# A change to a kernel

A Trainium2 kernel in raw Bass. Each change is traced through the code before it is run; then its result is given, and at the end why.

## The inputs

From the reference program:

~~~python
D_MODEL = 1024
BATCH = 1
SEQ = 256
DEPTH = 1
GRID_W = 64
CTX_LEN = 256
HG_HEADS = 4
HG_DK = 128
HG_DV = 128
GLA_HEADS = 4
GLA_DK = 64
GLA_DV = 128
GLA_GATE_RANK = 16
GLA_GATE_NORM = 16.0
HG_KW = HG_HEADS * HG_DK
HG_VW = HG_HEADS * HG_DV
GLA_KW = GLA_HEADS * GLA_DK
GLA_VW = GLA_HEADS * GLA_DV
D_MIX = HG_VW + GLA_VW
CHUNK = 64
PEER_HEADS = 8
PEER_NKEYS = 128
PEER_EXPERTS = PEER_NKEYS * PEER_NKEYS
PEER_DQ = 256
PEER_TOPK = 16
PEER_BLOCK = 128
ALPHA = (2.0 * DEPTH) ** 0.25
BETA = (8.0 * DEPTH) ** -0.25
EPS = 1e-6
LB_FLOOR = 1e-30
IN_SPLITS = (HG_KW, HG_KW, HG_KW, HG_VW, HG_VW, GLA_KW, GLA_KW, GLA_VW, GLA_VW, GLA_GATE_RANK, GLA_GATE_RANK)
D_IN = sum(IN_SPLITS)
IN_SPLIT_POINTS = [int(p) for p in np.cumsum(IN_SPLITS)[:-1]]
DEPTH_2 = 2
Q_BLOCK = 128
D_MIX_2 = D_MODEL
LRU_WIDTH = D_MIX_2 // 2
LRU_BLOCKS = 8
LRU_BLOCK_W = LRU_WIDTH // LRU_BLOCKS
CONV_W = 4
RG_C = 8.0
ATTN_WIDTH = D_MIX_2 - LRU_WIDTH
DIFF_HEADS = 4
DIFF_DH = DIFF_VDIM // 2
def setup_inputs(seed=0):
    out = dict(first_inputs(seed))
    for name, value in second_inputs(seed + 1).items():
        if name != "x":
            out[name + "_2"] = value
    return out
def setup_inputs(seed=0):
    import zlib
    import numpy as np
    out = dict(_drawn_inputs(seed))
    spreads = {}
    factors = {'ctx': 3.005,
     'c_ctx': 3.117,
     'b_ada': 3.127,
     'b_gk': 8.0,
     'hg_norm': 8.0,
     'gla_norm': 8.0,
     'ln1_g_2': 3.965,
     'ln2_g_2': 2.983,
     'gate_a_b_2': 8.0,
     'gate_x_b_2': 8.0,
     'lam_q1_2': 8.0,
     'lam_k1_2': 4.793,
     'lam_k2_2': 3.232,
     'subln_g_2': 8.0,
     'final_g_2': 2.889}
    for name, (base, spread) in spreads.items():
        noise = np.random.default_rng([zlib.crc32(name.encode()), seed]).standard_normal(out[name].shape)
        drawn = base * np.exp(spread * noise) if base else spread * noise
        out[name] = __import__('jax').numpy.asarray(drawn.astype(out[name].dtype))
    for name, factor in factors.items():
        out[name] = (out[name] * factor).astype(out[name].dtype)
    return out
~~~

## The kernel

This version passes the check below. Parts that the changes do not touch are left out, as marked.

~~~python
import math
from contextlib import ExitStack
import numpy as np
import concourse.bass as bass
from concourse import mybir
F32 = mybir.dt.float32
F32R = mybir.dt.float32r
I32 = mybir.dt.int32
U32 = mybir.dt.uint32
BF16 = mybir.dt.bfloat16
ALU = mybir.AluOpType
ACT = mybir.ActivationFunctionType
AX = mybir.AxisListType
P = 128
D = 1024
C = D // P
N = 256
NC = 256
L = N + NC
U = 4
# ... lines 21 to 40 left out
EXPERTS = 8
# ... lines 42 to 54 left out
    at, out = 0, {}
# ... lines 56 to 62 left out
    def __init__(self, sem):
        self.sem = sem
        self.base = 0
    def at(self, k):
        return self.base + k
    def passed(self, k):
        self.base += k
class Steps:
    def __init__(self, eng, count, start=0):
        self.eng, self.count, self.k, self.start = eng, count, 0, start
# ... lines 73 to 76 left out
class Core:
    def __init__(self, nc, ctx):
        self.nc, self.ctx = nc, ctx
# ... lines 80 to 82 left out
        self.bank = [ctx.enter_context(nc.psum_tensor(f"bank{i}", [P, 512], F32)) for i in range(8)]
        self.slot = [ctx.enter_context(nc.sbuf_tensor(f"slot{u}", [P, C, P], F32)) for u in range(U)]
        self.landed = [self.count(f"tile_landed_{u}") for u in range(U)]
        self.tiles_used = self.count("tiles_used")
        self.bank_free = self.count("bank_free")
        self.pair_free = self.count("pair_free")
    def sb(self, ctx, name, shape, dt=F32):
        return ctx.enter_context(self.nc.sbuf_tensor(name, shape, dt))
    def count(self, name):
        if name not in self.counts:
            self.counts[name] = self.spare.pop() if self.spare else Count(self.ctx.enter_context(self.nc.semaphore(name)))
        return self.counts[name]
# ... lines 95 to 98 left out
        for count, k in reached:
# ... lines 100 to 105 left out
    def load_tile(self, sp, u, tile):
        sp.dma_start(self.slot[u][:].rearrange("p c m -> p (c m)"), tile).then_inc(self.landed[u].sem, 16)
def project(core, tiles, T, products, evacuate, next_tiles):
    nc = core.nc
    used, free = core.tiles_used, core.bank_free
# ... lines 111 to 141 left out
    def __init__(self, core, ctx, name, source, n):
        self.source = source
        self.high, self.low = (core.sb(ctx, f"{name}_{part}", [P, C, n], F32R) for part in ("high", "low"))
        self.made = False
class Halver:
    def __init__(self, core, ctx, name, places=None):
        self.core = core
        if places is None:
            places = tuple(core.sb(ctx, f"{name}_tile_{part}", [P, 2, C, P], F32R) for part in ("high", "low"))
        self.tile_hi, self.tile_lo = places
        self.hi_ready, self.lo_ready, self.hi_used, self.moving_split, self.low_split = (
            core.count(n) for n in ("tile_high_ready", "tile_low_ready", "tile_high_used", "moving_high", "moving_low"))
# ... lines 154 to 156 left out
    def high(self, act, place, i):
        core, u = self.core, place % U
        act.wait_ge(core.landed[u].sem, core.landed[u].at(16 * (place // U + 1)) + i * 16)
        act.wait_ge(self.hi_used.sem, self.hi_used.at(place + 1) + i * 4)
        act.wait_ge(self.lo_ready.sem, self.lo_ready.at(place + 1) + i * 4)
        core.nc.scalar.activation(self.tile_hi[:, place % 2], core.slot[u][:], ACT.Copy).then_inc(self.hi_ready.sem, 1)
    def lower(self, dve, place, i):
        core, slot = self.core, self.core.slot[place % U]
        if not isinstance(i, int) or place + 4 * i >= 2:
            dve.wait_ge(core.tiles_used.sem, core.tiles_used.at(place - 1) + i * 4)
# ... lines 167 to 183 stand in the diff
        self.core.load_tile(sp, place % U, tile)
    def split_high(self, act, split):
        for c in range(C):
            self.core.nc.scalar.activation(split.high[:, c, :], split.source[:, c, :], ACT.Copy).then_inc(self.moving_split.sem, 1)
# ... lines 188 to 192 left out
    def passed(self, tiles, split_moving):
        self.hi_ready.passed(tiles)
        self.hi_used.passed(tiles + 2)
        self.lo_ready.passed(tiles + 2)
        self.moving_split.passed(C if split_moving else 0)
        self.low_split.passed(C if split_moving else 0)
def project_split(core, halver, tiles, T, split, lo, n, evacuate, next_tiles):
    used, free = core.tiles_used, core.bank_free
    rounds = T // U
    fresh = not split.made
    split.made = True
    cut = lambda t: (lambda c: t[:, c, lo:lo + n])
    with core.nc.Block() as block:
# ... lines 206 to 223 left out
        def _(pe):
            if fresh:
                pe.wait_ge(halver.low_split.sem, halver.low_split.at(C))
# ... lines 227 to 233 stand in the diff
                dve.wait_ge(used.sem, used.at(u + 1) + i * U)
                evacuate(dve, t, u).then_inc(free.sem, 1)
# ... lines 236 to 262 left out
    mean_ready, centred, squared = core.count("mean_ready"), core.count("centred"), core.count("squared")
    var_ready, std_ready = core.count("var_ready"), core.count("std_ready")
    scaled, shifted, own = core.count("scaled"), core.count("shifted"), core.count("norm_vector_steps")
    mean, var, std, rstd = core.bank[4], core.bank[5], work[:, 0], work[:, 1]
# ... lines 267 to 318 left out
    shifted.passed(sum(C for g in groups if g[3] is not None))
def kernel_program(nc, a):
    with ExitStack() as ctx:
        core = Core(nc, ctx)
        vec = core.sb(ctx, "vec", [P, NVEC])
        const = core.sb(ctx, "const", [P, 4, P])
        core.avg = core.sb(ctx, "avg", [P, P])
        core.avg_head = core.sb(ctx, "avg_head", [P, P])
        core.zeros = core.sb(ctx, "zeros", [P, P])
        core.vcols = lambda name: vec[:, COLS[name][0]:COLS[name][0] + COLS[name][1]]
        core.col = lambda name, j: vec[:, COLS[name][0] + j:COLS[name][0] + j + 1]
        core.ident = const[:, 0, :]
        core.rot = const[:, 1, :]
        core.iota = const[:, 2, :]
        core.before = const[:, 3, :]
        core.x1 = core.sb(ctx, "x1", [P, C, N])
        core.mod = core.sb(ctx, "mod", [P, 48, 2])
        core.mod2 = core.sb(ctx, "mod2", [P, DEPTH_2 * 48, 1])
        core.c2s = core.sb(ctx, "c2s", [P, C, 1])
        core.gain = core.sb(ctx, "gain", [P, DEPTH_2, 2, C])
        core.rate = core.sb(ctx, "lru_rate", [P, DEPTH_2, 2, 4])
        first_mixer(core, a, vec, const)
        retrieval(core, a)
        core.h = core.sb(ctx, "h", [P, C, N])
# ... lines 343 to 351 left out
def front(core, ctx, a, vec, const):
# ... lines 353 to 356 left out
    high, low, tile_hi, tile_lo = 0, 16, 32, 40
    Z, LA, ZT, K, Q, H, LAT, MASK, ACC, SMALL = 48, 72, 96, 114, 138, 144, 160, 168, 172, 176
    V = tile_hi
    def at(name, kb, shape, dt=F32):
        return nc.alloc_sbuf_tensor_at(name, shape, dt, offset=arena + int(kb * KB))
# ... lines 362 to 379 left out
    RING = 12
# ... lines 381 to 402 left out
    mix = core.x1
    b = z
    TILES = [0, 1, 2, 3, 4, 5, 6, 7, 8, 9, 10, 11, 12, 13, 14, 15] + [*range(24, 32)] + [*range(16, 24)]
    T = len(TILES)
    HALVED = 12
# ... lines 408 to 413 left out
    pair = lambda t: (t if t < 4 else t + 2)
    S = core.count
# ... lines 416 to 422 left out
    silued, mean_ready, centred, squared, var_ready, std_ready, rooted, normal, column, modded = (S(n) for n in (
        "vector_silu", "mean_ready", "centred", "squared", "var_ready", "std_ready", "opening_root", "normalised", "mod_columns_made", "mod_added"))
    turned = S("h_by_columns_made")
    h_made, h_high, h_low = S("h_made"), S("moving_high"), S("moving_low")
    hi_ready, lo_ready, hi_used, used, emptied = (S(n) for n in (
        "front_tile_high", "front_tile_low", "front_high_used", "front_tiles_used", "front_tiles_emptied"))
# ... lines 429 to 432 left out
    g_abs, g_exp, g_soft, g_ls, g_diff, g_gap, keyed, g_low, e_exp, e_log, la_made, landed_g = (S(n) for n in (
        "gate_abs", "gate_exp", "softplus_ready", "log_sigmoid_ready", "key_log_ready", "gate_excess_abs", "keys_ready", "gate_clamped",
        "gate_excess_exp", "excess_ready", "la_made", "gla_scaled"))
# ... lines 436 to 441 left out
    q_decay, q_ready, o_made, o_squared, o_rooted, o_recip, o_normed, o_turned, mixed, sg_made = (S(n) for n in (
        "query_decay", "queries_decayed", "mixer_outputs_made", "head_squared", "head_root", "head_reciprocal", "head_normed_done", "head_turned",
        "head_mixed", "head_gates"))
# ... lines 445 to 1136 left out
    def __init__(self, core, ctx_sb, name, x, out, gain, shift, banks):
        self.core, self.x, self.out, self.gain, self.shift = core, x, out, gain, shift
        self.mean, self.var = (b[:, 0:N] for b in banks)
        self.xc, self.sq = ctx_sb(f"{name}_centred", [P, C, N]), ctx_sb(f"{name}_squares", [P, C, N])
        self.std, self.rstd = (ctx_sb(f"{name}_{part}", [P, N]) for part in ("std", "rstd"))
        self.mean_ready, self.centred, self.squared, self.var_ready, self.std_ready, self.inverted, self.scaled, self.shifted = (
            core.count(f"{name}_{part}") for part in ("mean_ready", "centre_done", "square_done", "var_done", "std_done", "inverse_done", "scale_done", "shift_done"))
    def tensor_mean(self, pe, c):
        ins = self.core.nc.tensor.matmul(self.mean, self.core.avg[:], self.x[:, c, :], start=(c == 0), stop=(c == C - 1))
# ... lines 1146 to 1174 left out
    def passed(self):
        for count, k in ((self.mean_ready, 1), (self.centred, C), (self.squared, C), (self.var_ready, 1), (self.std_ready, 1), (self.inverted, 1),
                         (self.scaled, C), (self.shifted, C)):
            count.passed(k)
def mixer_to_query(core, a, mix, h, within, halver, split, qt, keys):
    nc = core.nc
    place = [32.0]
# ... lines 1182 to 1190 left out
    loaded, late_loaded, doubled, used, added = core.count("residual_loaded"), core.count("late_out_loaded"), core.count("residual_scaled"), core.tiles_used, core.count("residual_gated")
    keys_loaded = core.count("keys_loaded")
    tile = [core.slot[t] for t in range(U)] + late
    free, T = core.bank_free, 16
    rounds = T // U
    split.made = True
# ... lines 1197 to 1200 left out
    with nc.Block() as block:
        @block.sync
        def _(sp):
# ... lines 1204 to 1213 left out
            for u in range(U):
                halver.reload(sp, T + u, 0, a["peer_u"][u])
        @block.tensor
# ... lines 1217 to 1223 stand in the diff
                    pe.wait_ge(halver.hi_ready.sem, halver.hi_ready.at(u + 1))
                    pe.wait_ge(halver.lo_ready.sem, halver.lo_ready.at(u + 3))
                for c in range(C):
                    pe.wait_ge(halver.low_split.sem, halver.low_split.at(c + 1))
                    for u in range(2):
# ... lines 1229 to 1231 left out
                        low = nc.tensor.matmul(out, halver.tile_lo[:, u, c, :], split.high[:, c, :], start=False, stop=(c == C - 1))
# ... lines 1233 to 1292 left out
            def low(c):
                dve.wait_ge(two.shifted.sem, two.shifted.at(c + 1))
                nc.vector.tensor_tensor(split.low[:, c, :], h[:, c, :], split.high[:, c, :].bitcast(F32), ALU.subtract).then_inc(halver.low_split.sem, 1)
# ... lines 1296 to 1343 left out
EARLY = EARLY_IN_CHOICE + EARLY_IN_SPREAD
# ... lines 1345 to 1688 left out
def idle_products(core, bank, n):
    for i in range(n):
        core.nc.tensor.matmul(core.bank[bank][:, :].rearrange("p (o n) -> p o n", o=4), core.zeros[:],
                              core.zeros[:].rearrange("p (o n) -> p o n", o=1).broadcast_to([P, 4, P]), start=True, stop=True)
def zero_banks(core, pe, banks):
    for b in banks:
        core.nc.tensor.matmul(core.bank[b][:, :].rearrange("p (o n) -> p o n", o=4), core.zeros[:], core.zeros[:].rearrange("p (o n) -> p o n", o=1).broadcast_to([P, 4, P]), start=True, stop=False, skip_group_check=True)
def experts(core, ctx, a, weights, split, side, early):
# ... lines 1697 to 1709 left out
    S = DEPTH_2 * 6
# ... lines 1711 to 1721 left out
    with nc.Block() as block:
        @block.sync
        def _(sp):
# ... lines 1725 to 1763 left out
            for u in range(U):
                halver.reload(sp, TOTAL + u, 0, a["w_in_2"][u])
# ... lines 1766 to 1772 stand in the diff
                pe.wait_ge(halver.hi_ready.sem, halver.hi_ready.at(place + 1) + i * 4)
                for tt in range(2):
                    for part in (act_hi, act_lo):
                        for b in range(2):
                            last = nc.tensor.matmul(core.bank[4 + 2 * tt + b][:, :], tokens(part, tt), v_hi[:, b, :], start=False, stop=False,
                                                    skip_group_check=True)
                last.then_inc(halver.hi_used.sem, 1)
                pe.wait_ge(halver.lo_ready.sem, halver.lo_ready.at(place + 3) + i * 4)
                for tt in range(2):
                    for b in range(2):
                        last = nc.tensor.matmul(core.bank[4 + 2 * tt + b][:, :], tokens(act_hi, tt), v_lo[:, b, :], start=False, stop=stop,
                                                skip_group_check=True)
# ... lines 1785 to 1800 left out
            def round_(j, rows=(None, None)):
                for w in range(2):
                    if rows[w] is not None:
                        add_rows(rows[w])
                    pe.wait_ge(geled.sem, geled.at(w + 1) + j * 2)
                    dot(1 + 2 * w, j + B0, 1 - w)
                    pe.wait_ge(weighed.sem, weighed.at(E + w + 1) + j * 2)
                    add(2 + 2 * w, j + B0, w)
# ... lines 1809 to 1845 left out
            def round_(j):
                for w in range(2):
                    act.wait_ge(used.sem, used.at(E + 2 * w) + j * 4)
                    act.wait_ge(weighed.sem, weighed.at(E + w - 1) + j * 2)
                    gelu(w)
                    act_to_high(w, E + w, j * 2)
                    high(2 + 2 * w, j + B0)
                    high(3 + 2 * w, j + B0)
# ... lines 1854 to 2002 left out
def second_block(core, a):
    nc = core.nc
    with ExitStack() as ctx:
        sb = lambda name, shape, dt=F32: core.sb(ctx, name, shape, dt)
        cos = sb("cos", [P, N])
        sin = sb("sin", [P, N])
        hide = sb("hide", [P, 2, N])
        lam = sb("lam", [P, DEPTH_2, 1])
        x = core.x1
        router = sb("router_w", [P, C, EXPERTS])
        for l in range(DEPTH_2):
            m = lambda s, l=l: core.mod2[:, 48 * l + 8 * s:48 * l + 8 * s + 8, 0]
            moe = l % 2 == 1
# ... lines 2016 to 2038 stand in the diff
        for c in range(C):
            pe.wait_ge(self.squared.sem, self.squared.at(c + 1))
            last = self.core.nc.tensor.matmul(self.var, self.core.avg[:], self.sq[:, c, :], start=(c == 0), stop=(c == C - 1))
        last.then_inc(self.var_ready.sem, 1)
# ... lines 2043 to 2055 left out
    def low(self, dve, c):
        nc, split, halver = self.core.nc, self.split, self.halver
        dve.wait_ge(self.scaled.sem, self.scaled.at(c + 1))
        dve.wait_ge(halver.moving_split.sem, halver.moving_split.at(self.splits + c + 1))
        nc.vector.scalar_tensor_tensor(split.low[:, c, :], self.out[:, c, :], self.shift[:, c:c + 1], split.high[:, c, :].bitcast(F32),
                                       ALU.add, ALU.subtract).then_inc(halver.low_split.sem, 1)
    def squares(self, act, ready=None):
# ... lines 2063 to 2069 stand in the diff
        nc.scalar.activation(self.std[:], self.var, ACT.Sqrt, bias=self.core.col("eps", 0)).then_inc(self.std_ready.sem, 1)
        if between is not None:
# ... lines 2072 to 2079 left out
    def passed(self):
        for count, k in ((self.squared, C), (self.var_ready, 1), (self.std_ready, 1), (self.inverted, 1), (self.scaled, C),
                         (self.shifted, C if self.split is None else 0)):
            count.passed(k)
        if self.split is not None:
            self.halver.moving_split.passed(C)
            self.halver.low_split.passed(C)
class FromFeedForward:
    def __init__(self, core, x, first, gate, products):
        self.core, self.x, self.first, self.gate, self.products = core, x, first, gate, products
        self.added = core.count("ffn_added")
    def tensor(self, pe):
        pass
# ... lines 2093 to 2099 left out
    def passed(self):
        self.added.passed(C)
# ... lines 2102 to 2111 left out
    def part(self, tt, half):
        return self.by_token[:, tt, 512 * half:512 * half + 512], self.core.bank[4 + 2 * tt + half][:, :]
# ... lines 2114 to 2189 left out
    def passed(self):
        for count, k in ((self.kept_0, 2), (self.kept_1, 2), (self.turned, 4), (self.joined, C), (self.mean_ready, 1), (self.centred, C), (self.squared, C),
                         (self.var_ready, 1), (self.rooted, 1), (self.inverted, 1), (self.scaled, C), (self.moved, C), (self.gained, 4), (self.rated, 3),
                         (self.rate_steps, 3)):
            count.passed(k)
class Positions:
# ... lines 2196 to 2240 left out
    def scalar(self, act):
# ... lines 2242 to 2246 left out
        nc.scalar.activation(self.cos[:], self.turns[:], ACT.Sin, scale=-1.0, bias=self.core.col("halfpi", 0)).then_inc(self.done.sem, 1)
        act.wait_ge(self.angle.sem, self.angle.at(2))
        nc.scalar.activation(self.ls[:], self.ls[:], ACT.Exp).then_inc(self.done.sem, 1)
# ... lines 2250 to 2256 stand in the diff
    z = sb("z", [P, 12, N])
    v = sb("v", [P, 2, 512])
    mix = sb("mix", [P, C, N])
    wg = sb("gate_w", [P, 2, T4, P])
    wo = [sb(f"out_tile_{t}", [P, C, P]) for t in range(C)]
    lru = nc.sbuf_base
# ... lines 2263 to 2272 stand in the diff
    normed = sb("att_normed", [P, H, 2, P])
# ... lines 2274 to 2280 stand in the diff
    EARLY_SPLIT, MIDDLE_SPLIT = [2, 3, 4, 5] if l == 1 else [], []
    HALVED = EARLY_SPLIT + MIDDLE_SPLIT + [n for n in range(T) if 4 <= ORDER[n] < 8]
# ... lines 2283 to 2288 stand in the diff
    tile_lo = lambda k: halver.tile_lo[:, RING.index(k) % 2] if k in RING else spare[HALVED[k]][:]
# ... lines 2290 to 2301 left out
    out_at = lambda t: core.bank[4 + t // 2][:, (t % 2) * N:(t % 2) * N + N]
    with nc.Block() as block:
        @block.sync
        def _(sp):
# ... lines 2306 to 2310 left out
            for n in range(4, T):
# ... lines 2312 to 2316 left out
                if n >= 8 and n < 16:
                    sp.dma_start(wo[n - 8][:].rearrange("p c m -> p (c m)"), a["w_out_2"][n - 8 + 8 * l]).then_inc(out_loaded.sem, 16)
            if next_tiles is not None:
# ... lines 2320 to 2338 stand in the diff
                for c in range(C):
                    nc.tensor.matmul(out, tile_hi(k)[:, c, :], split.high[:, c, :], start=(c == 0), stop=False)
                    last = nc.tensor.matmul(out, tile_hi(k)[:, c, :], split.low[:, c, :], start=False, stop=False)
# ... lines 2342 to 2454 left out
            pe.wait_ge(lru_mixed.sem, lru_mixed.at(1))
            for c in range(4):
# ... lines 2457 to 2473 stand in the diff
                    pe.wait_ge(second.shifted.sem, second.shifted.at(c + 1))
                    last = nc.tensor.matmul(core.bank[3][0:EXPERTS, 0:N], router[:, c, :], h[:, c, :], start=(c == 0), stop=(c == C - 1))
                last.then_inc(logits_made.sem, 1)
        @block.scalar
        def _(act):
            def tile_high(k):
                n = HALVED[k]
                u = n % U
                act.wait_ge(core.landed[u].sem, core.landed[u].at(16 * (n // U + 1)))
                if previous(k) is not None:
# ... lines 2484 to 2493 stand in the diff
            def early_highs():
# ... lines 2495 to 2565 left out
                                         accum_out=sums[:, g, tt:tt + 1]).then_inc(o_squared.sem, 1)
            act.wait_ge(o_squared.sem, o_squared.at(8))
# ... lines 2568 to 2576 stand in the diff
            flat = lambda t: t[:].rearrange("p t n -> p (t n)")
            both = lambda t: t[:].rearrange("p (o n) -> p o n", o=1).broadcast_to([P, 2, N])
# ... lines 2579 to 2692 left out
            for g in range(2):
                nc.vector.tensor_tensor(normed[:, 2 * g:2 * g + 2].rearrange("p h t n -> p (h t) n"), core.bank[g][:, :].rearrange("p (k n) -> p k n", n=P),
                                        roots[:, 2 * g:2 * g + 2, :].rearrange("p h (t o) -> p (h t) o", o=1).broadcast_to([P, 4, P]), ALU.mult)\
                    .then_inc(o_normed.sem, 1)
            for g in range(2):
# ... lines 2698 to 2709 stand in the diff
                     (lru_exp, 1), (lru_tanh, 1), (lru_sq, 1), (lru_ready, 1), (lru_root, 1), (lru_in, 2), (scanned, 4), (lru_mixed, 1), (half_turned, 4),
                     (half_used, 4), (roped, 4), (scored, 8), (softened, 16), (shifted, 8), (expd, 16), (finished, 16), (mixed, 8), (flipped, 4),
# ... lines 2712 to 2714 left out
    for count, k in ((high_made, K), (high_used, K), (low_made, K), (halver.moving_split, C), (halver.low_split, C)):
# ... lines 2716 to 2740 stand in the diff
                for u in range(U):
                    halver.reload(sp, U * R1 + u, i, down[i * U + u])
            for u in range(U):
# ... lines 2744 to 2779 stand in the diff
                round_(U * R1, i, None, False)
        @block.vector
        def _(dve):
            def hidden(w, i):
# ... lines 2784 to 2786 left out
                nc.vector.tensor_tensor(whole[:, w, :], sg[:, w, :], core.bank[2 * w + 1][:, 0:N], ALU.mult).then_inc(own.sem, 1)
                nc.vector.tensor_tensor(hi, sg[:, w, :], core.bank[2 * w + 1][:, 0:N], ALU.mult).then_inc(free.sem, 1)
# ... lines 2789 to 2803 stand in the diff
                round_(U * R1, i, None, False)
    used.passed(U * R)
    free.passed(FT)
# ... lines 2807 to 2812 stand in the diff
def routed_feed_forward(core, ctx, a, x, gate):
# ... lines 2814 to 2824 left out
    sq, std, rstd = sb("end_squares", [P, C, N]), sb("end_std", [P, N]), sb("end_rstd", [P, N])
    logits_made, copied, scored, own, picked_top, expd, chosen_made, ranked, totalled, flipped, flips, table_made = (core.count(x) for x in (
# ... lines 2827 to 2861 left out
    T = T1 + T2
# ... lines 2863 to 3304 left out
~~~

## The check

Each version is built for the chip and then run in the instruction-level simulator with its race detector on. The run must end, and the outputs must be finite and agree with the reference within bounds. A version can fail by a data race, a semaphore race, a deadlock, NaN or inf, wrong values, a read of memory that it has not written, or a refusal by the build. The simulator fills memory that was never written with NaN and refuses most reads of bytes that still belong to an earlier tile.

## Change 1, to the kernel above

~~~diff
--- before.py
+++ after.py
@@ -167,17 +167,18 @@
         dve.wait_ge(self.hi_ready.sem, self.hi_ready.at(place + 1) + i * 4)
         core.nc.vector.tensor_tensor(self.tile_lo[:, place % 2], slot[:], self.tile_hi[:, place % 2].bitcast(F32), ALU.subtract)\
             .then_inc(self.lo_ready.sem, 1)
-    def products(self, pe, place, i, out, high, low, opens, closes):
-        core, nc, skip = self.core, self.core.nc, not (opens and closes)
+    def products(self, pe, place, i, out, high, low, opens=None, whole=True):
+        core, nc = self.core, self.core.nc
+        opens = opens if opens is not None else lambda c: c == 0
         pe.wait_ge(self.hi_ready.sem, self.hi_ready.at(place + 1) + i * 4)
         for c in range(C):
-            nc.tensor.matmul(out(c), self.tile_hi[:, place % 2, c, :], high(c), start=(opens and c == 0), stop=False, skip_group_check=skip)
-            last = nc.tensor.matmul(out(c), self.tile_hi[:, place % 2, c, :], low(c), start=False, stop=False, skip_group_check=skip)
+            nc.tensor.matmul(out(c), self.tile_hi[:, place % 2, c, :], high(c), start=opens(c), stop=False, skip_group_check=not whole)
+            last = nc.tensor.matmul(out(c), self.tile_hi[:, place % 2, c, :], low(c), start=False, stop=False, skip_group_check=not whole)
         last.then_inc(self.hi_used.sem, 1)
         pe.wait_ge(self.lo_ready.sem, self.lo_ready.at(place + 3) + i * 4)
         for c in range(C):
             last = nc.tensor.matmul(out(c), self.tile_lo[:, place % 2, c, :], high(c), start=False,
-                                    stop=(closes and c == C - 1), skip_group_check=skip)
+                                    stop=(whole and c == C - 1), skip_group_check=not whole)
         last.then_inc(core.tiles_used.sem, 1)
     def reload(self, sp, place, i, tile):
         sp.wait_ge(self.lo_ready.sem, self.lo_ready.at(place - 1) + i * 4)
@@ -227,7 +228,7 @@
             with pe.Fori(0, rounds) as i:
                 for u in range(U):
                     pe.wait_ge(free.sem, free.at(u + 1) + i * U)
-                    halver.products(pe, u, i, lambda c: core.bank[u][:, 0:n], cut(split.high), cut(split.low), True, True)
+                    halver.products(pe, u, i, lambda c: core.bank[u][:, 0:n], cut(split.high), cut(split.low))
         @block.vector
         def _(dve):
             def empty(t, u, i):
@@ -1217,7 +1218,7 @@
         def _(pe):
             def project(u, i):
                 pe.wait_ge(free.sem, free.at(u + 1) + i * U)
-                halver.products(pe, u, i, lambda c: core.bank[u][:, 0:N], lambda c: split.high[:, c, :], lambda c: split.low[:, c, :], True, True)
+                halver.products(pe, u, i, lambda c: core.bank[u][:, 0:N], lambda c: split.high[:, c, :], lambda c: split.low[:, c, :])
             def project_two():
                 for u in range(2):
                     pe.wait_ge(free.sem, free.at(u + 1))
@@ -1766,7 +1767,7 @@
         @block.tensor
         def _(pe):
             def dot(place, i, w):
-                halver.products(pe, place, i, lambda c: core.bank[w][:, 0:N], lambda c: split.high[:, c, :], lambda c: split.low[:, c, :], True, True)
+                halver.products(pe, place, i, lambda c: core.bank[w][:, 0:N], lambda c: split.high[:, c, :], lambda c: split.low[:, c, :])
             def add(place, i, w, stop=False):
                 v_hi, v_lo = (t[:, place % 2].rearrange("p (b c) m -> p b (c m)", b=2) for t in (halver.tile_hi, halver.tile_lo))
                 tokens = lambda t, tt: t[:, w, tt * P:tt * P + P]
@@ -2016,23 +2017,25 @@
             with ExitStack() as c2:
                 split = Split(core, c2, f"layer_{l}", core.h, N)
                 halver = Halver(core, c2, f"layer_{l}")
+                after_rstd = core.sb(c2, f"after_rstd_{l}", [P, N])
                 with ExitStack() as c1:
                     mix_layer(core, c1, a, l, x, m, cos, sin, hide, lam, None if moe else lambda u: a["ffn_gu"][u % 2, u // 2], router if moe else None,
-                              split, halver)
+                              split, halver, after_rstd)
                 if not moe:
                     with ExitStack() as c1:
-                        feed_forward(core, c1, a["ffn_gu"], a["ffn_d"], lambda u: a["w_in_2"][20 + u], split, halver)
+                        feed_forward(core, c1, a["ffn_gu"], a["ffn_d"], lambda u: a["w_in_2"][20 + u], split, halver, after_rstd)
             if moe:
                 with ExitStack() as c1:
                     routed_feed_forward(core, c1, a, x, m(5))
 def lambda_init(l):
     return 0.8 - 0.6 * float(np.exp(-0.3 * l))
 class NormParts:
-    def __init__(self, core, ctx, name, x, out, gain, shift, bank, room, halver=None, split=None, splits=0):
+    def __init__(self, core, ctx, name, x, out, gain, shift, bank, room, halver=None, split=None, splits=0, rstd=None):
         self.core, self.x, self.out, self.gain, self.shift, self.var = core, x, out, gain, shift, bank[:, 0:N]
         self.halver, self.split, self.splits = halver, split, splits
         self.sq = room[:, 0:C, :]
-        self.std, self.rstd = (core.sb(ctx, f"{name}_{part}", [P, N]) for part in ("std", "rstd"))
+        self.std = core.sb(ctx, f"{name}_std", [P, N])
+        self.rstd = rstd if rstd is not None else core.sb(ctx, f"{name}_rstd", [P, N])
         self.squared, self.var_ready, self.std_ready, self.inverted, self.scaled, self.shifted = (core.count(f"{kind}_{part}") for kind in (name.rsplit("_", 1)[0],) for part in (
             "squared", "var_ready", "std_ready", "inverted", "scaled", "shifted"))
     def tensor(self, pe):
@@ -2063,7 +2066,9 @@
         for c in range(C):
             if ready is not None:
                 ready(c)
-            self.core.nc.scalar.activation(self.sq[:, c, :], self.x[:, c, :], ACT.Square).then_inc(self.squared.sem, 1)
+            self.square(c)
+    def square(self, c):
+        self.core.nc.scalar.activation(self.sq[:, c, :], self.x[:, c, :], ACT.Square).then_inc(self.squared.sem, 1)
     def scalar(self, act, between=None):
         nc = self.core.nc
         act.wait_ge(self.var_ready.sem, self.var_ready.at(1))
@@ -2250,7 +2255,8 @@
     def passed(self):
         for count, k in ((self.loaded, 48), (self.own, self.steps.k), (self.angle, 2), (self.done, 4)):
             count.passed(k)
-def mix_layer(core, ctx, a, l, x, mods, cos, sin, hide, lam, next_tiles, router, split, halver):
+AHEAD = 6
+def mix_layer(core, ctx, a, l, x, mods, cos, sin, hide, lam, next_tiles, router, split, halver, after_rstd):
     nc = core.nc
     H, T4 = 4, 4
     sb = lambda name, shape, dt=F32: core.sb(ctx, f"{name}_{l}", shape, dt)
@@ -2263,10 +2269,12 @@
     conv, r, i_, av, th, a2, gy = (sb(name, [P, T4, N]) for name in ("conv", "lru_r", "lru_i", "lru_a", "lru_th", "lru_a2", "lru_gy"))
     rate = core.rate[:, l]
     gate = mods(2)
+    qk_at = nc.sbuf_base
     qk = sb("qk", [P, 8, N])
     turned_sin = sb("half_sin", [P, 2, N])
     s = sb("att", [P, 16, N])
     mx, tot = sb("att_max", [P, 16]), sb("att_tot", [P, 16])
+    pt_at = nc.sbuf_base
     pt = sb("att_t", [P, H, 2, N])
     junk = sb("att_junk", [P, P])
     sums, roots = sb("att_sums", [P, H, 2]), sb("att_roots", [P, H, 2])
@@ -2274,7 +2282,8 @@
     h = core.h
     first = NormParts(core, ctx, f"before_{l}", x, h, core.gain[:, l, 0], mods(0), core.bank[5 if l == 0 else 0], z)
     opening = FromExperts(core, x, first, s) if l == 0 else FromFeedForward(core, x, first, core.mod2[:, 40:48, 0], core.tiles_used.at(0))
-    second = NormParts(core, ctx, f"after_{l}", x, h, core.gain[:, l, 1], mods(3), core.bank[0], z, *((halver, split, C) if next_tiles is not None else ()))
+    second = NormParts(core, ctx, f"after_{l}", x, h, core.gain[:, l, 1], mods(3), core.bank[3 if next_tiles is not None else 0], z,
+                       *((halver, split, C) if next_tiles is not None else ()), rstd=after_rstd)
     pos = Positions(core, ctx, a, cos, sin, hide, lam, s[:, 8:16, :]) if l == 0 else None
     ORDER = [0, 1, 2, 3, 8, 12, 9, 13, 10, 14, 11, 15, 16, 17, 18, 19, 4, 5, 6, 7]
     T = len(ORDER)
@@ -2283,6 +2292,14 @@
     K = len(HALVED)
     RING = [k for k in range(K) if HALVED[k] not in (2, 3)]
     ahead = next_tiles is not None
+    if ahead:
+        early = lambda name, at: nc.alloc_sbuf_tensor_at(f"layer_{l}_next_{name}", [P, C, P], F32R, offset=at)
+        next_hi = [early(f"high_{u}", qk_at + 4096 * u)[:] for u in range(U)] + [halver.tile_hi[:, u] for u in range(AHEAD - U)]
+        next_lo = [early(f"low_{u}", (qk_at + 4096 * (U + u)) if u < 2 else (pt_at + 4096 * (u - 2)))[:] for u in range(U)]\
+            + [halver.tile_lo[:, u] for u in range(AHEAD - U)]
+        g_high, g_low = (nc.alloc_sbuf_tensor_at(f"layer_{l}_gained_{part}", [P, C, N + 2], F32R, offset=lru + 9 * 1024 * k) for k, part in enumerate(("high", "low")))
+        shift_twice = mods(3).rearrange("p (c o) -> p c o", o=1).broadcast_to([P, C, 2])
+        gained_high, gained_low = core.count("gained_high"), core.count("gained_low")
     high_made, high_used, low_made = (core.count(n) for n in ("layer_tile_high", "layer_tile_high_used", "layer_tile_low"))
     spare = [nc.alloc_sbuf_tensor_at(f"layer_{l}_early_tile_{k}", [P, C, P], F32R, offset=lru + 4096 * (k + 1)) for k in range(4)]
     tile_hi = lambda k: halver.tile_hi[:, RING.index(k) % 2] if k in RING else spare[HALVED[k] - 2][:]
@@ -2320,19 +2337,28 @@
                 for u in range(U):
                     sp.wait_ge(low_made.sem, low_made.at(HALVED.index(T - U + u) + 1))
                     core.load_tile(sp, u, next_tiles(u))
+                for n in range(U, AHEAD):
+                    sp.wait_ge(halver.lo_ready.sem, halver.lo_ready.at(2 + n - U + 1))
+                    core.load_tile(sp, n - U, next_tiles(n))
         @block.tensor
         def _(pe):
-            def pair():
+            def pair_chunk(first_tile, c, banks, high, low):
+                for u in range(2):
+                    out = core.bank[banks[u]][:, 0:high.shape[-1]]
+                    nc.tensor.matmul(out, next_hi[first_tile + u][:, c, :], high[:, c, :], start=(c == 0), stop=False)
+                    of_high = nc.tensor.matmul(out, next_hi[first_tile + u][:, c, :], low[:, c, :], start=False, stop=False)
+                    of_low = nc.tensor.matmul(out, next_lo[first_tile + u][:, c, :], high[:, c, :], start=False, stop=(c == C - 1))
+                    if c == C - 1:
+                        of_high.then_inc(halver.hi_used.sem, 1)
+                        of_low.then_inc(used.sem, 1)
+            def pair_of_gained(chunks):
+                for c in chunks:
+                    pe.wait_ge(gained_low.sem, gained_low.at(1 + c + 1))
+                    pair_chunk(0, c, (4, 5), g_high, g_low)
+            def pair_of_normed():
                 for c in range(C):
                     pe.wait_ge(halver.low_split.sem, halver.low_split.at(C + c + 1))
-                    for u in range(2):
-                        out = core.bank[u][:, 0:N]
-                        nc.tensor.matmul(out, halver.tile_hi[:, u, c, :], split.high[:, c, :], start=(c == 0), stop=False)
-                        high = nc.tensor.matmul(out, halver.tile_hi[:, u, c, :], split.low[:, c, :], start=False, stop=False)
-                        low = nc.tensor.matmul(out, halver.tile_lo[:, u, c, :], split.high[:, c, :], start=False, stop=(c == C - 1))
-                        if c == C - 1:
-                            high.then_inc(halver.hi_used.sem, 1)
-                            low.then_inc(used.sem, 1)
+                    pair_chunk(2, c, (2, 3), split.high, split.low)
             def split_tile(k, out):
                 pe.wait_ge(halver.low_split.sem, halver.low_split.at(C))
                 pe.wait_ge(high_made.sem, high_made.at(k + 1))
@@ -2457,17 +2483,29 @@
                 out_chunk(c)
             for g in range(2):
                 turn_back(g)
-            for c in range(4, C):
+            for c in range(4, 6 if ahead else C):
                 pe.wait_ge(heads_mixed.sem, heads_mixed.at(c // 2 - 1))
                 out_chunk(c)
-            pe.wait_ge(o_normed.sem, o_normed.at(2))
-            second.tensor(pe)
-            idle_products(core, 1, 3)
             if ahead:
-                for u in range(2):
-                    pe.wait_ge(halver.hi_ready.sem, halver.hi_ready.at(u + 1))
-                    pe.wait_ge(halver.lo_ready.sem, halver.lo_ready.at(u + 3))
-                pair()
+                pe.wait_ge(heads_mixed.sem, heads_mixed.at(2))
+                for b in range(4):
+                    for c in (6, 7):
+                        for t in (2 * b, 2 * b + 1):
+                            last = nc.tensor.matmul(out_at(t), wo[t][:, c, :], mix[:, c, :], start=False, stop=(c == C - 1), skip_group_check=True)
+                    last.then_inc(out_made.sem, 1)
+                pe.wait_ge(halver.hi_ready.sem, halver.hi_ready.at(2))
+                pe.wait_ge(halver.lo_ready.sem, halver.lo_ready.at(2 + 2))
+                pe.wait_ge(out_added.sem, out_added.at(4))
+                pair_of_gained(range(2))
+                second.tensor(pe)
+                pair_of_gained(range(2, C))
+                pe.wait_ge(halver.hi_ready.sem, halver.hi_ready.at(4))
+                pe.wait_ge(halver.lo_ready.sem, halver.lo_ready.at(2 + 4))
+                pair_of_normed()
+            else:
+                pe.wait_ge(o_normed.sem, o_normed.at(2))
+                second.tensor(pe)
+                idle_products(core, 1, 3)
             if router is not None:
                 pe.wait_ge(router_loaded.sem, router_loaded.at(16))
                 for c in range(C):
@@ -2484,10 +2522,10 @@
                     act.wait_ge(high_used.sem, high_used.at(previous(k) + 1))
                     act.wait_ge(low_made.sem, low_made.at(previous(k) + 1))
                 nc.scalar.activation(tile_hi(k), core.slot[u][:], ACT.Copy).then_inc(high_made.sem, 1)
-            def next_high(u):
-                act.wait_ge(used.sem, used.at(T))
-                act.wait_ge(core.landed[u].sem, core.landed[u].at(16 * (T // U + 1)))
-                nc.scalar.activation(halver.tile_hi[:, u], core.slot[u][:], ACT.Copy).then_inc(halver.hi_ready.sem, 1)
+            def next_high(n):
+                u = n % U
+                act.wait_ge(core.landed[u].sem, core.landed[u].at(16 * (T // U + 1 + n // U)))
+                nc.scalar.activation(next_hi[n], core.slot[u][:], ACT.Copy).then_inc(halver.hi_ready.sem, 1)
             def activations_high(first_chunk, last_chunk):
                 for c in range(first_chunk, last_chunk):
                     nc.scalar.activation(split.high[:, c, :], h[:, c, :], ACT.Copy).then_inc(halver.moving_split.sem, 1)
@@ -2568,9 +2606,19 @@
             nc.scalar.activation(sums[:], sums[:], ACT.Sqrt, scale=1.0 / P, bias=core.col("eps", 0)).then_inc(o_rooted.sem, 1)
             if ahead:
                 halver.credit(act)
-                next_high(0)
-                next_high(1)
-            second.squares(act, lambda c: act.wait_ge(out_added.sem, out_added.at(c + 1)))
+                act.wait_ge(used.sem, used.at(T))
+                for n in range(U):
+                    next_high(n)
+                act.wait_ge(lru_mixed.sem, lru_mixed.at(1))
+                nc.scalar.activation(g_high[:, :, N:N + 2], shift_twice, ACT.Copy).then_inc(gained_high.sem, 1)
+                for n in range(U, AHEAD):
+                    next_high(n)
+                for c in range(C):
+                    act.wait_ge(out_added.sem, out_added.at(c + 1))
+                    nc.scalar.activation(g_high[:, c, 0:N], x[:, c, :], ACT.Copy, scale=second.gain[:, c:c + 1]).then_inc(gained_high.sem, 1)
+                    second.square(c)
+            else:
+                second.squares(act, lambda c: act.wait_ge(out_added.sem, out_added.at(c + 1)))
             second.scalar(act)
         @block.vector
         def _(dve):
@@ -2698,12 +2746,31 @@
                 dve.wait_ge(o_turned.sem, o_turned.at(g + 1))
                 nc.vector.tensor_scalar(mix[:, 4 + 2 * g:6 + 2 * g, :], core.bank[2 + g][:, :].rearrange("p (k n) -> p k n", n=N),
                                         core.col(f"subln_g{l}", 0), 1.0 - lambda_init(l), ALU.mult, ALU.mult).then_inc(heads_mixed.sem, 1)
+            def next_low(n):
+                dve.wait_ge(halver.hi_ready.sem, halver.hi_ready.at(n + 1))
+                nc.vector.tensor_tensor(next_lo[n], core.slot[n % U][:], next_hi[n].bitcast(F32), ALU.subtract).then_inc(halver.lo_ready.sem, 1)
+            def gained_lower(c):
+                dve.wait_ge(gained_high.sem, gained_high.at(1 + c + 1))
+                nc.vector.scalar_tensor_tensor(g_low[:, c, 0:N], x[:, c, :], second.gain[:, c:c + 1], g_high[:, c, 0:N].bitcast(F32), ALU.mult, ALU.subtract)\
+                    .then_inc(gained_low.sem, 1)
             if ahead:
-                for u in range(2):
-                    halver.lower(dve, u, 0)
+                for n in range(U):
+                    next_low(n)
+                dve.wait_ge(gained_high.sem, gained_high.at(1))
+                nc.vector.tensor_tensor(g_low[:, :, N:N + 2], shift_twice, g_high[:, :, N:N + 2].bitcast(F32), ALU.subtract).then_inc(gained_low.sem, 1)
+                for n in range(U, AHEAD):
+                    next_low(n)
             for t in range(C):
                 dve.wait_ge(out_made.sem, out_made.at(t // 2 + 1))
                 nc.vector.scalar_tensor_tensor(x[:, t, :], out_at(t), gate[:, t:t + 1], x[:, t, :], ALU.mult, ALU.add).then_inc(out_added.sem, 1)
+                if ahead:
+                    dve.wait_ge(out_added.sem, out_added.at(t + 1))
+                    if t >= 3 and t % 2:
+                        gained_lower(t - 3)
+                        gained_lower(t - 2)
+            if ahead:
+                gained_lower(C - 2)
+                gained_lower(C - 1)
             dve.wait_ge(used.sem, used.at(T))
             second.vector(dve)
     for count, k in ((gates_loaded, 16), (out_loaded, 16 * C), (emptied, T), (conved, 16), (gate_made, 8), (gated, 8), (lru_scaled, 4),
@@ -2716,25 +2783,31 @@
         count.passed(k)
     if router is not None:
         router_loaded.passed(16)
+    if ahead:
+        gained_high.passed(C + 1)
+        gained_low.passed(C + 1)
     for u in range(U):
         core.landed[u].passed(16 * (T // U))
     for part in (opening, first, second, pos):
         if part is not None:
             part.passed()
-def feed_forward(core, ctx, gu, down, next_tiles, split, halver):
+def feed_forward(core, ctx, gu, down, next_tiles, split, halver, rstd):
     nc = core.nc
     hid_hi = core.sb(ctx, "hid_high", [P, FT, N], F32R)
     hid_lo = core.sb(ctx, "hid_low", [P, FT, N], F32R)
     whole = core.sb(ctx, "hid_whole", [P, 2, N])
     sg = core.sb(ctx, "silu", [P, 2, N])
+    up, shifts = core.sb(ctx, "up_scaled", [P, N]), core.sb(ctx, "ahead_shifts", [P, 2])
     used, free = core.tiles_used, core.pair_free
-    silued, ready, own = core.count("ffn_silu"), core.count("ffn_hidden"), core.count("ffn_vector_steps")
+    silued, ready, own, rescaled = core.count("ffn_silu"), core.count("ffn_hidden"), core.count("ffn_vector_steps"), core.count("ffn_rescaled")
     R1, R2 = 2 * FT // U, FT // U
     R = R1 + R2
     with nc.Block() as block:
         @block.sync
         def _(sp):
-            with sp.Fori(1, R1) as i:
+            for n in range(AHEAD, 2 * U):
+                halver.reload(sp, n - U, 1, gu[n % 2, n // 2])
+            with sp.Fori(2, R1) as i:
                 for u in range(U):
                     halver.reload(sp, u, i, gu[u % 2, i * 2 + u // 2])
             with sp.Fori(0, R2) as i:
@@ -2744,36 +2817,47 @@
                 halver.reload(sp, U * R + u, 0, next_tiles(u))
         @block.tensor
         def _(pe):
-            zero_banks(core, pe, range(4, 8))
-            def gate_and_up(i, start):
-                for u in range(start, U):
-                    if u % 2 == 0:
+            def gate_and_up(i):
+                for u in range(U):
+                    if u % 2 == 0 and not (isinstance(i, int) and u == 0):
                         pe.wait_ge(free.sem, free.at(u // 2 + 1) + i * 2)
-                    halver.products(pe, u, i, lambda c: core.bank[u][:, 0:N], lambda c: split.high[:, c, :], lambda c: split.low[:, c, :],
-                                    True, True)
-            gate_and_up(0, 2)
-            with pe.Fori(1, R1) as i:
-                gate_and_up(i, 0)
-            with pe.Fori(0, R2) as i:
+                    halver.products(pe, u, i, lambda c: core.bank[u][:, 0:N], lambda c: split.high[:, c, :], lambda c: split.low[:, c, :])
+            def down_part(i, u):
+                pe.wait_ge(ready.sem, ready.at(u + 1) + i * U)
+                if isinstance(i, int):
+                    part = lambda t: t[:, i * U + u, :]
+                else:
+                    part = lambda t: t[:, bass.ds(i * U + u, 1), :].rearrange("p o n -> p (o n)")
+                opens = isinstance(i, int) and u == 0
+                halver.products(pe, U * R1 + u, i, lambda m: core.bank[4 + m // 2][:, (m % 2) * N:(m % 2) * N + N],
+                                lambda m: part(hid_hi), lambda m: part(hid_lo), lambda m: opens and m % 2 == 0, False)
+            gate_and_up(1)
+            with pe.Fori(2, R1) as i:
+                gate_and_up(i)
+            for u in range(U):
+                down_part(0, u)
+            with pe.Fori(1, R2) as i:
                 for u in range(U):
-                    pe.wait_ge(ready.sem, ready.at(u + 1) + i * U)
-                    part = lambda t: t[:, bass.ds(i * U + u, 1), :].rearrange("p o n -> p (o n)")
-                    halver.products(pe, U * R1 + u, i, lambda m: core.bank[4 + m // 2][:, (m % 2) * N:(m % 2) * N + N],
-                                    lambda m: part(hid_hi), lambda m: part(hid_lo), False, False)
+                    down_part(i, u)
         @block.scalar
         def _(act):
             def silu(w, i):
                 act.wait_ge(used.sem, used.at(2 * w + 1) + i * U)
                 nc.scalar.activation(sg[:, w, :], core.bank[2 * w][:, 0:N], ACT.Silu).then_inc(silued.sem, 1)
-            def round_(place, i, before, here, start=0):
-                for u in range(start, U):
+            def round_(place, i, before, here):
+                for u in range(U):
                     halver.high(act, place + u, i)
                     if u == 1 and before is not None:
                         silu(1, before)
                     if u == 3 and here:
                         silu(0, i)
-            round_(0, 0, None, True, 2)
-            with act.Fori(1, R1) as i:
+            act.wait_ge(rescaled.sem, rescaled.at(3))
+            nc.scalar.activation(sg[:, 0, :], sg[:, 0, :], ACT.Silu, bias=shifts[:, 0:1]).then_inc(silued.sem, 1)
+            silu(1, 0)
+            for n in range(AHEAD, 2 * U):
+                halver.high(act, n - U, 1)
+            silu(0, 1)
+            with act.Fori(2, R1) as i:
                 round_(0, i, i - 1, True)
             round_(U * R1, 0, R1 - 1, False)
             with act.Fori(1, R2) as i:
@@ -2789,15 +2873,35 @@
                 dve.wait_ge(own.sem, own.at(w + 1) + i * 2)
                 dve.wait_ge(free.sem, free.at(2 + w + 1) + i * 2)
                 nc.vector.tensor_tensor(lo, whole[:, w, :], hi.bitcast(F32), ALU.subtract).then_inc(ready.sem, 1)
-            def round_(place, i, before, here, start=0):
-                for u in range(start, U):
+            def round_(place, i, before, here):
+                for u in range(U):
                     halver.lower(dve, place + u, i)
                     if u == 1 and before is not None:
                         hidden(1, before)
                     if u == 3 and here:
                         hidden(0, i)
-            round_(0, 0, None, True, 2)
-            with dve.Fori(1, R1) as i:
+            def rescale():
+                dve.wait_ge(used.sem, used.at(2))
+                for u in range(2):
+                    ins = nc.vector.tensor_copy(shifts[:, u:u + 1], core.bank[4 + u][:, N:N + 1])
+                ins.then_inc(rescaled.sem, 1)
+                for u, out in enumerate((sg[:, 0, :], up[:])):
+                    nc.vector.tensor_tensor(out, core.bank[4 + u][:, 0:N], rstd[:], ALU.mult).then_inc(rescaled.sem, 1)
+            def hidden_of_rescaled():
+                dve.wait_ge(rescaled.sem, rescaled.at(3))
+                dve.wait_ge(silued.sem, silued.at(1))
+                nc.vector.scalar_tensor_tensor(whole[:, 0, :], up[:], shifts[:, 1:2], sg[:, 0, :], ALU.add, ALU.mult).then_inc(own.sem, 1)
+                nc.vector.scalar_tensor_tensor(hid_hi[:, 0, :], up[:], shifts[:, 1:2], sg[:, 0, :], ALU.add, ALU.mult).then_inc(free.sem, 1)
+                dve.wait_ge(own.sem, own.at(1))
+                dve.wait_ge(free.sem, free.at(2 + 1))
+                nc.vector.tensor_tensor(hid_lo[:, 0, :], whole[:, 0, :], hid_hi[:, 0, :].bitcast(F32), ALU.subtract).then_inc(ready.sem, 1)
+            rescale()
+            hidden_of_rescaled()
+            hidden(1, 0)
+            for n in range(AHEAD, 2 * U):
+                halver.lower(dve, n - U, 1)
+            hidden(0, 1)
+            with dve.Fori(2, R1) as i:
                 round_(0, i, i - 1, True)
             round_(U * R1, 0, R1 - 1, False)
             with dve.Fori(1, R2) as i:
@@ -2807,6 +2911,7 @@
     silued.passed(FT)
     ready.passed(FT)
     own.passed(FT)
+    rescaled.passed(3)
     halver.passed(U * R, False)
     for u in range(U):
         core.landed[u].passed(16 * R)
~~~

### Trace

1. The diff in order:
- `Halver.products`: `opens` becomes a callable, `whole` replaces `closes`; three callers drop `True, True`.
- `second_block`: `after_rstd_{l}` `[P, N]`, passed to both layers.
- `NormParts`: takes an outside `rstd`; `square(c)` split out.
- `mix_layer`: `second` on bank 3 when `ahead`; `next_hi`/`next_lo` over `qk`, `half_sin`, `att`, `att_t`, and the halver; `g_high`/`g_low` over the LRU buffers; counts `gained_high`, `gained_low`; six tiles halved ahead, four multiplied on banks 4, 5 then 2, 3.
- `feed_forward`: `up`, `shifts`, count `rescaled`; zeroing of banks 4 to 7 removed; trips 0 and 1 unrolled; one `free` wait skipped.

2. Does `products` keep its flags? The default gives `start` at c = 0, `stop` at c = 7 and no skip, as `True, True` did. `down_part(0, 0)` opens for even m: each start clears the bits of bank 4 + m//2, and the odd m then overwrites its own columns. The Trainium skill's PSUM page states this: a start clears the bank's bits, and a clear bit means overwrite. So `zero_banks` is not missed.

3. Do the overlays fit? `qk` is 8192 bytes, `half_sin` 2048, `att` 16384: 26624 from `qk_at`. `next_hi` 0 to 3 take 0..16384 and `next_lo` 0, 1 take 16384..24576. `next_lo` 2, 3 fill the 8192 bytes of `pt`. `g_high` is 8·258·4 = 8256 bytes, under the 9216 spacing; `g_low` ends at 17472, inside the 28672 LRU bytes. For l = 0 `EARLY_SPLIT` is empty and the ring holds the four last tiles, so no `spare` tile is in use.

4. Do old readers finish first? `next_high` follows `act.wait_ge(o_squared.sem, o_squared.at(8))`, whose squares need attention outputs, hence `pt` and the scores. `used.at(T)` covers the halver tiles. `g_high` waits for `lru_mixed`. The LRU bodies are left out; the printed waits are consistent with safety.

5. Do the six ahead tiles count correctly? With credits of 2 (the `+3` in `products` implies it), `lo_ready` reaches 3 after tile 0, which releases the reload of slot 0 for n = 4. `next_high(4)` waits `16 * (T // U + 2)` on slot 0, its second new load. Tiles 4 and 5 go to `halver.tile_hi[:, 0]` and `[:, 1]`. No cycle: ACT's reload wait needs only `next_low(0)`, which needs `hi_ready` 1.

6. PSUM in the mix: `pair_of_gained` starts banks 4, 5 after `out_added.at(4)`, when t = 0..3 are read out. `second` sums in bank 3 after `heads_mixed.at(2)`. Bank 3 is reopened by `pair_of_normed` only after `low_split`, which follows the normalisation. DVE's `gained_lower(0)` at t = 3 needs `gained_high` 2, which needs `out_added` 1. No stall.

7. Arithmetic: bank 4 holds W·(gain·x) in 0..255 and W·shift in 256, 257. `rescale` multiplies by `rstd`, `Silu` takes `shifts[:, 0:1]` as bias, and `up + shifts[:, 1:2]` gives the other factor. This matches normalising first.

8. `feed_forward` tile 6, `halver.high(act, 2, 1)`: `landed[2].at(16) + 16` = 32 (tiles 2 and 6), `hi_used.at(3) + 4` = 7 (credit 2, tiles 0 to 4), `lo_ready.at(3) + 4` = 7 (tiles 0 to 4 lowered). Tile 7 needs `hi_used` 8 and `lo_ready` 8. The lowered tiles are all from `mix_layer`. Counts agree.

9. `gate_and_up(1)` on PE: u = 0 skips the `free` wait; banks 0 and 1 were not used by tiles 0 to 3, so PSUM needs none. It waits `hi_ready.at(1) + 4` = 5 and `lo_ready` 7, both reached in the mix. u = 1 has no `free` wait. u = 2 waits `free.at(2) + 2` = 4, which is `hidden(1, 0)`. So PSUM reuse is right.

10. What else did the skipped wait order? In the old code tile 4 waited `free.at(1) + 2` = 3, the increment of `hidden(0, 0)`, before multiplying. `silu(0, 1)` then waited on tile 4 through `used`, so it was behind DVE's reads of `sg[:, 0]`. Is that chain still there? New ACT order: wait `rescaled` 3; `Silu` in place on `sg[:, 0, :]`, `silued` 1; `silu(1, 0)` on `used` 3; highs of tiles 6 and 7; `silu(0, 1)` with `act.wait_ge(used.sem, used.at(1) + 4)` = 5, writing `sg[:, 0, :]`.

11. DVE order: `rescale`; wait `silued` 1; then `nc.vector.scalar_tensor_tensor(whole[:, 0, :], up[:], shifts[:, 1:2], sg[:, 0, :], ...)` incrementing `own`, and the same into `hid_hi` incrementing `free` to 3. Both read `sg[:, 0]`.

12. Does any ACT wait between the two `Silu` writes depend on those reads?
- `used` 3: from the mix.
- `landed` 32: the reloads wait `lo_ready` 5 and 6, from the mix.
- `hi_used` 7, 8 and `used` 5: PE tiles 4 and 5, u = 0 and 1, which step 9 shows wait on nothing from DVE in this block.
- `lo_ready` 7, 8: tiles 4 and 5, from the mix.
None touches `free` 3, `own` 1 or `ready` 1. Step 9's closing covers PSUM only. ACT's write of `sg[:, 0]` for tile 4 is unordered against DVE's two reads for tile 0. The Trainium skill's overview page says engines run in parallel and meet only through semaphores.

13. Could timing hide it? Tile 4 is 24 matmuls, so values may well come out right, but no wait orders them. Later trips are safe: u = 0 at i = 2 waits `free.at(1) + 4` = 5, after `hidden(0, 1)`. `sg[:, 1]` is safe: its next write needs `used` 7, behind `free` 4.

14. Remaining places: DVE's bank 4, 5 reads precede `down_part(0, 0)` through `ready` 1. The lowering of tile 6 waits `tiles_used.at(1) + 4` = 5, tile 4's end. `rescaled` increments 1 + 2 = 3 and passes 3. The added space is about 1 KiB per buffer.

15. Ranking: the one fault found is the missing order on `sg[:, 0, :]` between `silu(0, 1)` on ACT and `hidden_of_rescaled` on DVE. It is missing on every schedule, so a detector working from semaphores should report it though the numbers may be right. The forecast is a data race.

Verdict before the run: it fails with a data race (chance of passing: 14 in 100).

### Result

The version failed with a data race.

~~~text
RaceCondition: Single-core race (core 0)
WRITE(silu) without proper synchronization with prior op READ(silu) which is DVE instruction #1717, but this WRITE is only synchronized with DVE instructions through #1715.
Prior Instruction I-14574 : DVE TensorScalarPtr out=[dt.float32r@hid_high_set:[[6144, 128], [1, 256]]] in=[dt.float32@up_scaled_set:[[256, 128], [1, 256]], dt.float32@ahead_shifts_set+1:[[2, 128], [1, 1]], dt.float32@silu_set:[[512, 128], [1, 256]]] op0=AluOpType.add reverse0=False op1=AluOpType.mult reverse1=False apply_transpose=False is_tensor_scalar_addr=False is_scalar_tensor_tensor=True is_tensor_tensor_scan=False negate_second_output=False  update:S[pair_free]++1
Current Instruction I-14443 : ACT Activation wait:S[tiles_used]>=305 out=[dt.float32@silu_set:[[512, 128], [1, 256]]] in=[dt.float32@bank0_set:[[512, 128], [1, 256]], 0, 1, 0] func=ActivationFunctionType.Silu  update:S[ada_first_landed_3]++1
~~~

## Trying a fix

Step 12 found this: WRITE is `silu(0, 1)`, whose `tiles_used` wait is 305; READ #1717 is the `hid_hi` product incrementing `pair_free`. ACT must wait for `free` 3. Placing that wait on ACT, not PE, keeps tile 4's early multiplication.

~~~diff
--- before.py
+++ after.py
@@ -2857,4 +2857,5 @@
             for n in range(AHEAD, 2 * U):
                 halver.high(act, n - U, 1)
+            act.wait_ge(free.sem, free.at(2 + 1))
             silu(0, 1)
             with act.Fori(2, R1) as i:
~~~

`free` 3 is raised by the second read of `sg[:, 0, :]`, and the first precedes it on DVE, so the write follows both. DVE needs only `rescaled` and `silued` 1 to get there, both due before this wait, so no cycle appears. The next increment of `free` follows DVE's own wait for 3, so the count is safe. `sg[:, 1, :]` stays behind `free` 4. A later fault hidden by this stop, or wrong values, remains the risk. Chance of passing: 85 in 100.

The patched version passed the check.

The run confirms that the one added wait clears the reported race and that the build, the waits and the values hold; the patched version was not run on a chip. It cures the fault, since ACT's write now follows both reads. It gives up the overlap of `silu(0, 1)` with those reads. Restoring tile 4's `free` wait on PE would also order them, but would give up part of the change.

## Why change 1 failed

The deciding rule is the simulator's race check: a write must be ordered after every earlier read of the same bytes on another engine, by a wait or by a chain of waits. Before the change, tile 4 waited `free.at(1) + 2` before multiplying, so its `used` count carried DVE's reads to ACT. The Trainium skill's overview calls unsynchronised concurrent access a real hazard, and the missing wait is missing on a chip too.

The trace in hindsight. The trace's forecast was right, by the real cause. Step 12 decided it, with steps 9 to 11: it checked each ACT wait between the two `Silu` writes and found none that reaches `free` 3 or `own` 1.

Step 14 is false in "about 1 KiB per buffer": `after_rstd` and `up` are 256 × 4 = 1024 bytes per partition, but `shifts` is 2 × 4 = 8. Step 1 miscounts too: besides its three callers, `gate_and_up` in `feed_forward` drops `True, True`, so four do; nothing later rested on it.

Step 4 rested on left-out LRU lines, and step 5 inferred the credit of 2. The patched version keeps the overlays and the skipped wait on PE and passes, so in the simulator those doubts close. No second fault showed.

To carry over. When a wait is dropped because the memory that it was written for is free, check what else it ordered, also through the counts of later instructions. Here a bank-free wait also protected a `silu` buffer in SBUF that another engine reads and the next trip rewrites.
